# A change to a kernel

A Trainium2 kernel in Tile. Each change is traced through the code before it is run; then its result is given, and at the end why.

## The inputs

From the reference program:

~~~python
D_MODEL = 1024
BATCH = 1
SEQ = 2048
DEPTH = 1
GRID_W = 64
CTX_LEN = 256
N_MIXERS = 3
EPS = 1e-6
D_FF = -(-8 * D_MODEL // (3 * 256)) * 256
D_RNN = (4 * D_MODEL // 3) // 256 * 256
LRU_BLOCK_W = 128
LRU_BLOCKS = D_RNN // LRU_BLOCK_W
LRU_C = 8.0
CONV_W = 4
CONV_LEFT = 2
NA_HEAD_DIM = 64
NA_HEADS = D_MODEL // NA_HEAD_DIM
WIN_ROWS = 8
WIN_COLS = 16
HG_DK = 128
HG_HEADS = D_MODEL // HG_DK
HG_DV = D_MODEL // HG_HEADS
HG_CHUNK = 64
kernel_name = 'hybrid_rglru_natten_hgrn2_prefix_trunk'
_drawn_inputs = setup_inputs
def setup_inputs(seed: int = 0) -> dict:
    key = jax.random.key(seed)
    ks = iter(jax.random.split(key, 32))
    def nrm(shape, scale):
        return scale * jax.random.normal(next(ks), shape, jnp.float32)
    n_a, n_b, n_c = [len(range(kind, DEPTH, N_MIXERS)) for kind in range(N_MIXERS)]
    u = jax.random.uniform(next(ks), (n_a, 2, D_RNN), jnp.float32, 0.9, 0.999)
    s = u ** (1.0 / LRU_C)
    inp = {}
    inp['x'] = nrm((BATCH, SEQ, D_MODEL), 1.0)
    inp['c'] = nrm((BATCH, D_MODEL), 1.0)
    inp['ctx'] = nrm((BATCH, CTX_LEN, D_MODEL), 1.0)
    inp['c_ctx'] = nrm((D_MODEL,), 1.0)
    inp['mod_w'] = nrm((DEPTH, D_MODEL, 6 * D_MODEL), D_MODEL ** -0.5)
    inp['mod_b'] = nrm((DEPTH, 6 * D_MODEL), 0.02)
    inp['norm_mix_g'] = 1.0 + nrm((DEPTH, D_MODEL), 0.02)
    inp['norm_ffn_g'] = 1.0 + nrm((DEPTH, D_MODEL), 0.02)
    inp['ffn_w_gu'] = nrm((DEPTH, D_MODEL, 2 * D_FF), D_MODEL ** -0.5)
    inp['ffn_w_down'] = nrm((DEPTH, D_FF, D_MODEL), D_FF ** -0.5)
    inp['lru_w_in'] = nrm((n_a, D_MODEL, 2 * D_RNN), D_MODEL ** -0.5)
    inp['lru_conv_w'] = nrm((n_a, CONV_W, D_RNN), CONV_W ** -0.5)
    inp['lru_conv_b'] = nrm((n_a, D_RNN), 0.02)
    inp['lru_gate_w'] = nrm((n_a, 2, 2, LRU_BLOCKS, LRU_BLOCK_W, LRU_BLOCK_W), LRU_BLOCK_W ** -0.5)
    inp['lru_gate_b'] = nrm((n_a, 2, 2, D_RNN), 0.02)
    inp['lru_lambda'] = jnp.log(s) - jnp.log1p(-s)
    inp['lru_w_out'] = nrm((n_a, D_RNN, D_MODEL), D_RNN ** -0.5)
    inp['na_w_qkv'] = nrm((n_b, D_MODEL, 3 * D_MODEL), D_MODEL ** -0.5)
    inp['na_q_norm_g'] = 1.0 + nrm((n_b, NA_HEAD_DIM), 0.02)
    inp['na_k_norm_g'] = 1.0 + nrm((n_b, NA_HEAD_DIM), 0.02)
    inp['na_rpb'] = nrm((n_b, NA_HEADS, 2 * WIN_ROWS - 1, 2 * WIN_COLS - 1), 0.05)
    inp['na_w_o'] = nrm((n_b, D_MODEL, D_MODEL), D_MODEL ** -0.5)
    inp['hg_w_in'] = nrm((n_c, D_MODEL, 5 * D_MODEL), D_MODEL ** -0.5)
    inp['hg_lb_logits'] = nrm((DEPTH, D_MODEL), 0.1)
    inp['hg_norm_g'] = 1.0 + nrm((n_c, HG_DV), 0.02)
    inp['hg_w_o'] = nrm((n_c, D_MODEL, D_MODEL), D_MODEL ** -0.5)
    return inp
def setup_inputs(seed=0):
    import zlib
    import numpy as np
    out = dict(_drawn_inputs(seed))
    spreads = {}
    factors = {'ctx': 3.35, 'norm_mix_g': 3.055, 'norm_ffn_g': 8.0, 'lru_gate_b': 8.0}
    for name, (base, spread) in spreads.items():
        noise = np.random.default_rng([zlib.crc32(name.encode()), seed]).standard_normal(out[name].shape)
        drawn = base * np.exp(spread * noise) if base else spread * noise
        out[name] = __import__('jax').numpy.asarray(drawn.astype(out[name].dtype))
    for name, factor in factors.items():
        out[name] = (out[name] * factor).astype(out[name].dtype)
    return out
~~~

## The kernel

This version passes the check below. Parts that the changes do not touch are left out, as marked.

~~~python
import concourse.bass as bass
import concourse.tile as tile
from concourse import mybir
from concourse.masks import make_identity
F32 = mybir.dt.float32
F32R = mybir.dt.float32r
I32 = mybir.dt.int32
AF = mybir.ActivationFunctionType
ALU = mybir.AluOpType
PSUM = bass.MemoryType.PSUM
P = 128
D = 1024
KD = D // P
R = 1280
NB = R // P
FF = 2816
NF = FF // P
T = 2048
C = 512
NC_ = T // C
S = 2 * C
TC = 256
TX = TC + 2
EPS = 1e-6
LRU_C = 8.0
LD = 10
EV = 6
OPS = 6
RAWS = 4
WS = 9
class ByTag:
    def __init__(self, pools, groups):
        self.pool = {t: p for p, g in zip(pools, groups) for t in g}
    def tile(self, shape, dtype, *, tag, **kw):
        return self.pool[tag].tile(shape, dtype, tag=tag, **kw)
class Trunk:
    def __init__(self, tc, io):
        self.tc, self.nc, self.io = tc, tc.nc, io
        self.last_table = self.after = None
        self.manual = False
    def table(self, ins):
        if self.last_table is not None and not self.manual:
            self.behind(ins, self.last_table)
        self.last_table = ins.ins.name
        return ins
    def behind(self, ins, name):
        self.tc.add_manual_dep(
            ins.ins, name, mybir.DependencyInfo(mybir.DependencyClass.NoSync, mybir.DependencyReason.DATA),
            reason="order within a queue")
    def act(self, out, in_, func, bias=0.0, scale=1.0):
        return self.table(self.nc.scalar.activation(out, in_, func, bias=bias, scale=scale))
    def parts(self, raw, name, n=2 * C):
        nc = self.nc
        t = self.wp.tile([P, 2, n], F32R, tag="op", name=f"op_{name}", bufs=OPS)
        nc.scalar.copy(t[:, 0, :], raw)
        nc.vector.tensor_tensor(out=t[:, 1, :], in0=raw, in1=t[:, 0, :].bitcast(F32), op=ALU.subtract)
        return t
    def raw(self, src, name):
        t = self.wp.tile([P, 2 * C], F32, tag="raw", name=f"raw_{name}", bufs=RAWS)[:, : src.shape[-1]]
        dma = self.nc.sync.dma_start(t, src)
        self.last_raw = dma.ins.name
        if self.after:
            self.behind(dma, self.after)
        return t
    def unit(self, src, name, whole=False):
        with self.tc.high_priority(offset=self.w_off):
            raw = self.raw(src, name)
            t = self.parts(raw, name, src.shape[-1])
        return t if whole else (t[:, 0, :], t[:, 1, :])
    def mm3(self, ps, w, x, first, last, shared=False):
        mm = self.nc.tensor.matmul
        ins = mm(ps, w[0], x[0], start=first, stop=False, skip_group_check=shared)
        mm(ps, w[0], x[1], start=False, stop=False, skip_group_check=shared)
        mm(ps, w[1], x[0], start=False, stop=last, skip_group_check=shared)
        return ins
    def bank(self, name, n=C):
        if self.first:
            return self.pair(name)[:, :n]
        return self.pp.tile([P, C], F32, tag="ps", name=name, bufs=8)[:, :n]
    def rstd_of(self, ss, name):
        nc = self.nc
        n = ss.shape[-1]
        sm = lambda s, dt=F32: self.sp.tile([P, n], dt, tag=f"rs_{s}{n}", name=f"{name}_{s}", bufs=2)
# ... lines 84 to 88 left out
        for _ in range(3):
# ... lines 90 to 94 left out
    def spread(self, y, name):
        nc = self.nc
        n = y.shape[-1]
        diag = self.sp.tile([P, n, P], F32, tag="diag", name=f"{name}_diag", bufs=1)
        nc.vector.tensor_tensor(
            out=diag, in0=self.ident.unsqueeze(1).broadcast_to((P, n, P)),
            in1=y.unsqueeze(2).broadcast_to((P, n, P)), op=ALU.mult)
        ps = self.bank(f"{name}_bc", n * P)
        nc.tensor.matmul(ps, self.ones, diag.rearrange("p n t -> p (n t)"), start=True, stop=True)
        return ps
    def bc_sbuf(self, ps, name):
        n = ps.shape[-1]
        bc = self.sp.tile([P, C], F32, tag="bc", name=f"bc{name}", bufs=2)[:, :n]
        self.nc.scalar.copy(bc, ps)
        return bc
    def load(self, key, shape):
        t = self.cp.tile(list(shape), F32, name=f"c_{key}")
        self.nc.sync.dma_start(t, self.io[key])
        return t
    def constants(self):
        nc, cp = self.nc, self.cp
        self.ident = cp.tile([P, P], F32, name="ident")
        make_identity(nc, self.ident)
        self.ones = cp.tile([P, P], F32, name="ones")
# ... lines 119 to 121 left out
        self.g_mix = self.load("g_mix", (P, KD))
        self.lam = self.load("lam", (P, 2 * NB))
        self.sc = cp.tile([P, KD, 2], F32, name="silu_c")
        self.act(self.sc, cc, AF.Silu)
        self.mb1 = cp.tile([P, 48], F32, name="mod_b1")
        nc.vector.tensor_scalar_add(self.mb1, self.mod_b, 1.0)
    def constants_rest(self):
        cp = self.cp
        self.g_ffn = self.load("g_ffn", (P, KD))
        self.conv_w = self.load("conv_w", (P, NB, 4))
        self.conv_b = self.load("conv_b", (P, NB))
        self.gate_b = self.load("gate_b", (P, 2, 2, NB))
        self.state = cp.tile([P, 2, NB], F32, name="state")
        self.halo = cp.tile([P, NB, 4], F32, name="halo")
    def decay(self):
        nc, cp, lam = self.nc, self.cp, self.lam
        v = nc.vector
        t = lambda s: cp.tile([P, 2 * NB], F32, name=f"sp_{s}")
# ... lines 140 to 154 left out
        self.c_a = cp.tile([P, 2, NB], F32, name="c_a")
        self.c_t = cp.tile([P, 2, NB], F32, name="c_t")
        v.tensor_scalar_mul(self.c_a.rearrange("p d n -> p (d n)"), p, -LRU_C)
        v.tensor_scalar_mul(self.c_t.rearrange("p d n -> p (d n)"), p, 0.5 * LRU_C)
    def silu_row(self):
        self.sc_row = self.te.tile([P, D], F32, tag="row", name="silu_row", bufs=1)
        for q in range(2):
            row = self.spread(self.sc[:, 4 * q : 4 * q + 4, 0], f"silu{q}")
            self.nc.vector.tensor_copy(self.sc_row[:, q * C : (q + 1) * C], row)
    def mod_operands(self):
        nc = self.nc
        z = self.cp.tile([P, KD, 4], F32, name="mod_z")
        nc.vector.memset(z, 0.0)
        nc.vector.tensor_copy(z[:, :, 0:2], self.sc)
        st = self.cp.tile([P, KD, 4], F32R, name="mod_st")
        nc.vector.tensor_copy(st, z)
        nc.vector.tensor_tensor(out=st[:, :, 2:4], in0=self.sc, in1=st[:, :, 0:2].bitcast(F32), op=ALU.subtract)
        sel = self.cp.tile([P, 2], F32, name="sel")
        nc.vector.tensor_tensor(out=sel, in0=self.ident[:, 0:2], in1=self.ident[:, 2:4], op=ALU.add)
        self.mod_z, self.mod_st, self.sel = z, st, sel
    def mod_load(self, q):
        ts = []
        for half in range(2):
            t = self.hp.tile([P, KD // 2, C], F32, tag="hx", name=f"modf{q}_{half}", bufs=KD)
            self.nc.sync.dma_start(t, self.io["mod_f"][q, half])
            ts.append(t)
        return ts
    def mod_split(self, ts, q):
        return [self.parts(ts[1][:, 2 * j : 2 * j + 2, :].rearrange("p a c -> p (a c)"), f"modf{q}_{j}")
                for j in range(2)]
    def mod_quarter(self, q, ts, hl):
# ... lines 186 to 189 left out
        for k in range(4, KD):
            for w in range(2):
                x = hl[(k - 4) // 2][:, w, (k % 2) * C : (k % 2 + 1) * C]
                nc.tensor.matmul(ps, self.mod_st[:, k, :], x, start=False, stop=(k == KD - 1 and w == 1))
        rows = self.wp.tile([P, S], F32, tag="raw", name=f"mod_rows{q}", bufs=RAWS)[:4, :C]
        nc.scalar.copy(rows, ps)
# ... lines 196 to 200 left out
    def mod_apply(self, q, pc):
        v = self.nc.vector
        kb, part = (q // 2) * 4, q % 2
        ks = slice(kb, kb + 4)
        wide = lambda t: t.unsqueeze(2).broadcast_to((P, 4, 2))
        if part == 0:
            v.tensor_tensor(out=self.B[:, ks, :], in0=pc, in1=wide(self.mod_b[:, ks]), op=ALU.add)
        else:
            v.tensor_tensor(out=self.A[:, ks, :], in0=pc, in1=wide(self.mb1[:, KD + kb : KD + kb + 4]), op=ALU.add)
            v.tensor_tensor(out=self.A[:, ks, :], in0=self.A[:, ks, :], in1=wide(self.g_mix[:, ks]), op=ALU.mult)
    def mod_rest(self, m):
        nc = self.nc
        if m == 2 * KD:
            self.modv = self.cp.tile([P, 32], F32, name="modv")
        raw = self.wp.tile([P, D], F32, tag="raw", name=f"raw_mod{m}", bufs=RAWS)
        nc.sync.dma_start(raw, self.io["mod_t"][m])
        j = m - 2 * KD
        nc.vector.scalar_tensor_tensor(out=raw, in0=raw, scalar=1.0, in1=self.sc_row, op0=ALU.mult, op1=ALU.mult,
                                       accum_out=self.modv[:, j : j + 1])
        if m % KD == KD - 1:
            part = self.modv[:, j - KD + 1 : j + 1]
            nc.vector.tensor_tensor(out=part, in0=part, in1=self.mod_b[:, m - KD + 1 : m + 1], op=ALU.add)
        if m == 5 * KD - 1:
            self.A2 = self.cp.tile([P, KD], F32, name="A_ffn")
            nc.vector.scalar_tensor_tensor(out=self.A2, in0=self.modv[:, 16:24], scalar=1.0,
                                           in1=self.g_ffn, op0=ALU.add, op1=ALU.mult)
    def token_stats(self, t0, j, n, name):
        nc = self.nc
        xt = self.wp.tile([P, D], F32, tag="raw", name=f"xtok{name}{j}", bufs=RAWS)
        nc.sync.dma_start(xt, self.io["x"][t0 + j * P : t0 + (j + 1) * P])
        if j == 0:
            self.ss = self.cp.tile([P, n], F32, name=f"ss_{name}")
        nc.scalar.activation(xt, xt, AF.Square, accum_out=self.ss[:, j : j + 1])
        return self.rstd_of(self.ss, f"rstd_{name}") if j == n - 1 else None
    def column_stats(self, xs, n, name):
        nc = self.nc
        acc = self.wp.tile([P, S], F32, tag="raw", name=f"acc_{name}", bufs=RAWS)[:, :n]
        for k, x in enumerate(xs):
            if k == 0:
                nc.scalar.activation(acc, x, AF.Square)
            else:
                sq = self.wp.tile([P, S], F32, tag="raw", name=f"sq_{name}{k}", bufs=RAWS)[:, :n]
                nc.scalar.activation(sq, x, AF.Square)
                nc.vector.tensor_tensor(out=acc, in0=acc, in1=sq, op=ALU.add)
        return acc
    def context_extra(self, xc, bc):
        v = self.nc.vector
        for h, t in enumerate(xc):
            x = t[:, :, TC:]
            ks = slice(4 * h, 4 * h + 4)
            wide = lambda c: c[:, ks, 0:1].broadcast_to((P, 4, 2))
            v.tensor_tensor(out=x, in0=x, in1=bc.unsqueeze(1).broadcast_to((P, 4, 2)), op=ALU.mult)
            v.tensor_tensor(out=x, in0=x, in1=wide(self.A), op=ALU.mult)
            v.tensor_tensor(out=x, in0=x, in1=wide(self.B), op=ALU.add)
    def apply(self, items):
        v = self.nc.vector
        def scale(x, bc, a, b, h, l):
            v.scalar_tensor_tensor(out=x, in0=x, scalar=a, in1=bc, op0=ALU.mult, op1=ALU.mult)
        scale(*items[0])
        for i, (x, bc, a, b, h, l) in enumerate(items):
            self.nc.scalar.activation(h, x, AF.Identity, bias=b, scale=1.0)
            if i + 1 < len(items):
                scale(*items[i + 1])
            v.scalar_tensor_tensor(out=l, in0=x, scalar=b, in1=h.bitcast(F32), op0=ALU.add, op1=ALU.subtract)
    def apply_context(self, xc, bc):
        nc = self.nc
        ts = [self.hp.tile([P, 2, 2, TX], F32R, tag="hc", name=f"hc{j}", bufs=4) for j in range(KD // 2)]
        self.context_extra(xc, bc[:, 3 * P - 2 : 3 * P])
        for j, t in enumerate(ts):
            nc.scalar.copy(t[:, :, 0, TC:], xc[j // 2][:, 2 * j % 4 : 2 * j % 4 + 2, TC:])
        self.apply([(xc[k // 4][:, k % 4, :TC], bc[:, :TC], self.A[:, k, 1:2], self.B[:, k, 1:2],
                     ts[k // 2][:, k % 2, 0, :TC], ts[k // 2][:, k % 2, 1, :TC]) for k in range(KD)])
        for j, t in enumerate(ts):
            x = xc[j // 2][:, 2 * j % 4 : 2 * j % 4 + 2, TC:]
            nc.vector.tensor_tensor(out=t[:, :, 1, TC:], in0=x, in1=t[:, :, 0, TC:].bitcast(F32), op=ALU.subtract)
        self.hc = [(ts[k // 2][:, k % 2, 0, :], ts[k // 2][:, k % 2, 1, :]) for k in range(KD)]
    def hx_tiles(self, s):
        ts = [self.hp.tile([P, 2, S], F32R, tag="hx", name=f"hx{s}_{k}", bufs=KD) for k in range(KD)]
        return [(t[:, 0, :], t[:, 1, :]) for t in ts]
    def row_diag(self, y, name):
        n = y.shape[-1]
        t = self.wp.tile([P, S], F32, tag="raw", name=f"{name}_diag", bufs=RAWS)[:, : n * P]
        self.nc.vector.tensor_tensor(
            out=t.rearrange("p (n t) -> p n t", n=n), in0=self.ident.unsqueeze(1).broadcast_to((P, n, P)),
            in1=y.unsqueeze(2).broadcast_to((P, n, P)), op=ALU.mult)
        return t
    def row_bc(self, diag, name):
        n = diag.shape[-1]
        row = self.te.tile([P, S], F32, tag="bc1", name=f"bc{name}", bufs=1)[:, :n]
        ps = self.pair(f"{name}_bc")
        for a in range(0, n, C):
            self.nc.tensor.matmul(ps[:, a : a + C], self.ones, diag[:, a : a + C], start=True, stop=True)
        self.nc.scalar.copy(row, ps[:, :n])
        return row
    def pair(self, name):
        return self.pp.tile([P, S], F32, tag="p2", name=name, bufs=4)
    def project(self, s, ps, w, halves=(0, 1), ctx=None):
        for k in range(KD):
            ws = slice(k * P, (k + 1) * P)
            wk = (w[0][:, ws], w[1][:, ws])
            if ctx:
                mm = self.mm3(ps, wk, ctx[k], k == 0, k == KD - 1)
            for q in () if ctx else halves:
                qs = slice(q * C, (q + 1) * C)
                h, l = self.hx[s][k]
                mm = self.mm3(ps[:, qs], wk, (h[:, qs], l[:, qs]), k == 0, k == KD - 1)
        return mm
    def rec_unit(self, s, n, w):
        psc = None
        if s == 0:
            psc = self.pair(f"ps_recc_{n}")[:, :TX]
        ps = self.pair(f"ps_rec{s}_{n}")
        if s == 0:
            self.project(s, ps, w, (0,))
            self.project(s, psc, w, ctx=self.hc)
            self.project(s, ps, w, (1,))
        else:
            self.project(s, ps, w)
        return ps, psc
    def taps(self, u, ps, n, L, head):
        nc = self.nc
        cw, cb = self.conv_w[:, n], self.conv_b[:, n : n + 1]
        v = nc.vector
        if head is None:
            v.tensor_scalar(out=u[:, 0:4], in0=self.ones[:, 0:4], scalar1=cb, scalar2=None, op0=ALU.mult)
        else:
            v.tensor_copy(u[:, 0:4], head)
        nc.scalar.activation(u[:, 4 : 4 + L], ps, AF.Identity, bias=cb, scale=cw[:, 0:1])
        for i in range(1, 4):
            part = u[:, 4 - i : 4 - i + L]
            v.scalar_tensor_tensor(out=part, in0=ps, scalar=cw[:, i : i + 1], in1=part, op0=ALU.mult, op1=ALU.add)
    def u_parts(self, t, u):
        self.nc.scalar.copy(t[:, 0, :], u)
        self.nc.vector.tensor_tensor(out=t[:, 1, :], in0=u, in1=t[:, 0, :].bitcast(F32), op=ALU.subtract)
        return t
    def conv(self, s, n, ps, psc):
        v = self.nc.vector
        U = dict(s=s, n=n)
        if s == 0:
            uc = self.tp.tile([P, TC + 4], F32, tag="uc", name=f"uc_{n}", bufs=3)
            self.taps(uc, psc[:, :TC], n, TC, None)
            U["uc"] = uc[:, 2 : 2 + TC]
        u = self.te.tile([P, S + 4], F32, tag="u", name=f"u{s}_{n}", bufs=2)
        self.taps(u, ps, n, S, None if s == 0 else self.halo[:, n, :])
        if s == 0:
            last = u[:, S + 1 : S + 2]
            v.scalar_tensor_tensor(out=last, in0=psc[:, TC : TC + 1], scalar=self.conv_w[:, n, 3:4], in1=last,
                                   op0=ALU.mult, op1=ALU.add)
            v.tensor_copy(self.halo[:, n, :], u[:, S : S + 4])
        U["u"] = u[:, 2 : 2 + S]
        return U
    def conv_parts(self, U):
        s, n = U["s"], U["n"]
        if s == 0:
            cu = self.tp.tile([P, 2, TC], F32R, tag="cu", name=f"cu_{n}", bufs=2)
            U["cp"] = self.u_parts(cu, U["uc"])
        hl = self.wp.tile([P, 2, S], F32R, tag="op", name=f"uhl{s}_{n}", bufs=OPS)
        U["p"] = self.u_parts(hl, U["u"])
    def gate_unit(self, s, n, w):
        ps = self.pair(f"ps_gate{s}_{n}")
        self.project(s, ps, w)
        return ps
    def gate_out(self, s, n, ps):
        nc = self.nc
        if s == 1:
            g = self.hp.tile([P, S], F32, tag="hc", name=f"g{s}_{n}", bufs=4)
            self.act(g, ps, AF.Gelu_apprx_tanh)
            self.gel[n] = g
        else:
            g = self.wtile(f"g{s}_{n}")
            nc.scalar.copy(g, ps)
            nc.sync.dma_start(self.d_g[n], g)
    def wtile(self, name):
        return self.tp.tile([P, S], F32, tag="w", name=name, bufs=WS)
    def ctile(self, name):
        return self.tp.tile([P, 2, TC], F32, tag="cw", name=name, bufs=4)
    def z_unit(self, U, gw):
        nc = self.nc
        s, n = U["s"], U["n"]
        part = lambda t, a, b: (t[:, 0, a:b], t[:, 1, a:b])
        wg = lambda d, q: part(gw, (2 * d + q) * P, (2 * d + q + 1) * P)
        bias = lambda d, q: self.gate_b[:, d, q, n : n + 1]
        U["r"], U["i"] = [], []
        if s == 0:
            rc, ic = self.ctile(f"rc{n}"), self.ctile(f"ic{n}")
            psc = self.pair(f"ps_zc{n}").rearrange("p (d q t) -> p d q t", d=2, q=2)
            for d in range(2):
                for q in (1, 0):
                    self.mm3(psc[:, d, q, :], wg(d, q), part(U["cp"], 0, TC), q == 1, q == 0, shared=True)
            for d in range(2):
                for q, dst in ((1, ic), (0, rc)):
                    self.act(dst[:, d, :], psc[:, d, q, :], AF.Sigmoid, bias=bias(d, q))
            U["rc"], U["ic"] = rc, ic
        for d in range(2):
            r, i = self.wtile(f"r{s}_{n}_{d}"), self.wtile(f"i{s}_{n}_{d}")
            for q, dst in ((1, i), (0, r)):
                ps = self.pair(f"ps_z{s}_{n}_{d}{q}")
                for h in range(2):
                    self.mm3(ps[:, h * C : (h + 1) * C], wg(d, q), part(U["p"], h * C, (h + 1) * C), True, True)
                self.act(dst, ps, AF.Sigmoid, bias=bias(d, q))
            U["r"].append(r)
            U["i"].append(i)
    def z_inputs(self, U):
        nc = self.nc
        s, n = U["s"], U["n"]
        if s == 0:
            uc = U["uc"].unsqueeze(1).broadcast_to((P, 2, TC))
            nc.vector.tensor_tensor(out=U["ic"], in0=U["ic"], in1=uc, op=ALU.mult)
        for d in range(2):
            nc.vector.tensor_tensor(out=U["i"][d], in0=U["i"][d], in1=U["u"], op=ALU.mult)
        if s == 0:
            nc.sync.dma_start(self.d_ab[n][:, 0], U["r"][1])
            nc.sync.dma_start(self.d_ab[n][:, 1], U["i"][1])
    def scan_exp(self, U):
        s, n = U["s"], U["n"]
        ca, ct = (lambda d: self.c_a[:, d, n : n + 1]), (lambda d: self.c_t[:, d, n : n + 1])
        if s == 0:
            U["ac"] = self.ctile(f"ac{n}")
            for d in range(2):
                self.act(U["ac"][:, d, :], U["rc"][:, d, :], AF.Exp, scale=ca(d))
                self.act(U["rc"][:, d, :], U["rc"][:, d, :], AF.Tanh, scale=ct(d))
        U["a"] = [self.wtile(f"a{s}_{n}_{d}") for d in range(1 + s)]
        for d, a in enumerate(U["a"]):
            self.act(a, U["r"][d], AF.Exp, scale=ca(d))
            self.act(U["r"][d], U["r"][d], AF.Tanh, scale=ct(d))
    def scan_root(self, U):
        if U["s"] == 0:
            self.act(U["rc"], U["rc"], AF.Sqrt)
        for d in range(len(U["a"])):
            self.act(U["r"][d], U["r"][d], AF.Sqrt)
    def inflow(self, a, r, i):
        v = self.nc.vector
        v.scalar_tensor_tensor(out=r, in0=a, scalar=1.0, in1=r, op0=ALU.add, op1=ALU.mult)
        v.tensor_tensor(out=r, in0=r, in1=i, op=ALU.mult)
    def scan_context(self, U):
        v = self.nc.vector
        n, a, r, i = U["n"], U["ac"], U["rc"], U["ic"]
        self.inflow(a, r, i)
        for d in range(2):
            step = 1 - 2 * d
            v.tensor_tensor_scan(out=i[:, d, ::step], data0=a[:, d, ::step], data1=r[:, d, ::step], initial=0.0,
                                 op0=ALU.mult, op1=ALU.add)
            end = (TC - 1) * (1 - d)
            v.tensor_copy(self.state[:, d, n : n + 1], i[:, d, end : end + 1])
    def scan(self, U, d):
        nc = self.nc
        v = nc.vector
        s, n, a, r, i = U["s"], U["n"], U["a"][d], U["r"][d], U["i"][d]
        self.inflow(a, r, i)
        step, st = 1 - 2 * d, self.state[:, d, n : n + 1]
        v.tensor_tensor_scan(out=i[:, ::step], data0=a[:, ::step], data1=r[:, ::step], initial=st,
                             op0=ALU.mult, op1=ALU.add)
        if s == 0 or d == 1:
            end = (S - 1) * (1 - d)
            v.tensor_copy(st, i[:, end : end + 1])
        if s == 0:
            nc.sync.dma_start(self.d_hf[n], i)
    def rg_unit(self, n):
        nc = self.nc
        (f, b), g = self.rec.pop(n), self.gel.pop(n)
        nc.vector.tensor_tensor(out=f, in0=f, in1=b, op=ALU.add)
        nc.vector.tensor_tensor(out=f, in0=f, in1=g, op=ALU.mult)
        for q in range(2):
            nc.sync.dma_start(self.d_rg[2 + q][n // 2][:, n % 2, :], f[:, q * C : (q + 1) * C])
    def sweep1(self):
        nc, io = self.nc, self.io
        self.d_g = [self.dp.tile([P, S], F32, name=f"d_g{n}") for n in range(NB)]
        self.d_hf = [self.dp.tile([P, S], F32, name=f"d_hf{n}") for n in range(NB)]
        self.d_ab = [self.dp.tile([P, 2, S], F32, name=f"d_ab{n}") for n in range(NB)]
        self.d_rg = [[self.dp.tile([P, 2, C], F32, name=f"d_rg{c}_{n}") for n in range(NB // 2)] for c in range(NC_)]
        self.d_act = [[self.dp.tile([P, 2, C], F32, name=f"d_act{c}_{f}") for f in range(NF // 2)] for c in range(NC_)]
        self.d_x1 = [self.dp.tile([P, KD, C], F32, name=f"d_x1{c}") for c in range(NC_)]
        self.rec, self.gel, self.hx = {}, {}, {}
        blocks = [(s, n) for s in range(2) for n in range(NB)]
        order = {mybir.EngineType.PE, mybir.EngineType.Activation, mybir.EngineType.DVE}
        with self.tc.manual_schedule(engines=order):
            self.manual = True
            self.w_off = 0
            W, U0 = self.begin(blocks)
            self.w_off = 150
            self.blocks(blocks, W, U0)
            self.manual = False
    def fetch(self, W, kind, blocks, m):
        if m < len(blocks):
            src = self.io[dict(r="w_rec", g="w_gate", z="gate_w")[kind]][blocks[m][1]]
            W[kind, m] = self.unit(src, f"{kind}{m}", whole=kind == "z")
    def begin(self, blocks):
        nc, io = self.nc, self.io
        W = {}
        self.constants()
        mod = {0: self.mod_load(0)}
        xc = []
        for h in range(2):
            t = self.te.tile([P, 4, TX], F32, tag="u", name=f"xc{h}", bufs=2)
            nc.sync.dma_start(t, io["ctx_t"][:, 4 * h : 4 * h + 4, :])
            xc.append(t)
        mod[1] = self.mod_load(1)
        x0 = [self.wtile(f"x0_{k}") for k in range(KD)]
        for k in range(KD):
            nc.sync.dma_start(x0[k][:, :C], io["x_t"][0][:, k, :C])
        self.A = self.cp.tile([P, KD, 2], F32, name="A_mix")
        self.B = self.cp.tile([P, KD, 2], F32, name="B_mix")
        raw_r = self.raw(io["w_rec"][0], "r0")
        mod[2] = self.mod_load(2)
        mod[3] = self.mod_load(3)
        self.constants_rest()
        a, b = (lambda k: self.A[:, k, 0:1]), (lambda k: self.B[:, k, 0:1])
        first, second = slice(0, C), slice(C, S)
        self.mod_operands()
        self.silu_row()
        pm, hl = {}, {}
        hl[0] = self.mod_split(mod[0], 0)
        pm[0] = self.mod_quarter(0, mod[0], hl[0])
        acc = [self.column_stats([xc[k // 4][:, k % 4, :] for k in range(KD)], TX, "c")]
        hl[1] = self.mod_split(mod[1], 1)
        pm[1] = self.mod_quarter(1, mod[1], hl[1])
        self.decay()
        for q in range(2):
            self.mod_apply(q, pm[q])
        acc.append(self.column_stats([x0[k][:, :C] for k in range(KD)], C, "x"))
        ss = self.bank("ss_a")[:, :7]
        for i, (s, t0) in enumerate([(0, 0), (0, P), (0, TX - P)] + [(1, j * P) for j in range(4)]):
            nc.tensor.matmul(ss[:, i : i + 1], acc[s][:, t0 : t0 + P], self.ones[:, :1],
                             start=(i == 0), stop=(i == 6), skip_group_check=True)
        y = self.rstd_of(ss, "rstd_a")
        W["r", 0] = self.parts(raw_r, "r0")
        hl[2] = self.mod_split(mod[2], 2)
        diag = self.row_diag(y[:, 3:], "n1_0")
        pm[2] = self.mod_quarter(2, mod[2], hl[2])
        bc0 = self.row_bc(diag, "n1_0")
        bcc = self.bc_sbuf(self.spread(y[:, :3], "n1_c"), "n1_c")
        hx = self.hx[0] = self.hx_tiles(0)
        item = lambda k, cols, bc: (x0[k][:, cols], bc, a(k), b(k), hx[k][0][:, cols], hx[k][1][:, cols])
        self.apply([item(k, first, bc0) for k in range(4)])
        hl[3] = self.mod_split(mod[3], 3)
        pm[3] = self.mod_quarter(3, mod[3], hl[3])
        for q in (2, 3):
            self.mod_apply(q, pm[q])
        for k in range(4):
            y = self.token_stats(C, k, 4, "b")
        self.apply([item(k, first, bc0) for k in range(4, KD)])
        for k in range(KD):
            nc.sync.dma_start(x0[k][:, second], io["x_t"][0][:, k, second])
        self.fetch(W, "g", blocks, 0)
        t = W.pop(("r", 0))
        wr, wg = (t[:, 0, :], t[:, 1, :]), W.pop(("g", 0))
        pr, pg = self.pair("ps_rec0_0"), self.pair("ps_gate0_0")
        self.project(0, pr, wr, (0,))
        diag = self.row_diag(y, "n1_1")
        self.project(0, pg, wg, (0,))
        bc1 = self.row_bc(diag, "n1_1")
        self.apply_context(xc, bcc)
        psc = self.pair("ps_recc_0")[:, :TX]
        self.project(0, psc, wr, ctx=self.hc)
        self.apply([item(k, second, bc1) for k in range(KD)])
        self.project(0, pr, wr, (1,))
        self.project(0, pg, wg, (1,))
        self.fetch(W, "r", blocks, 1)
        U0 = self.conv(0, 0, pr, psc)
        self.conv_parts(U0)
        self.gate_out(0, 0, pg)
        return W, U0
    def blocks(self, blocks, W, U0):
        nc = self.nc
        M = len(blocks)
        rest = list(range(2 * KD, 6 * KD))
        U = {0: U0}
        turn = NB - 2
        def fetch(kind, m):
            self.fetch(W, kind, blocks, m)
        def modulation(n):
            for _ in range(n):
                if rest:
                    self.mod_rest(rest.pop(0))
        def rec(m):
            ps, psc = self.rec_unit(*blocks[m], W.pop(("r", m)))
            U[m] = self.conv(*blocks[m], ps, psc)
        def gate(m):
            return self.gate_unit(*blocks[m], W.pop(("g", m)))
        def z(m):
            self.z_unit(U[m], W.pop(("z", m)))
        for m in range(M + 1):
            p = m - 1 if m > 0 else None
            fetch("z", m)
            fetch("r", m + 2)
            if m == turn:
                diag = self.row_diag(y, "n1_2")
            else:
                modulation(2)
            if p is not None:
                self.scan_exp(U[p])
            if m + 1 < M and m + 1 != NB:
                rec(m + 1)
            if m == turn:
                row = self.row_bc(diag, "n1_2")
                xr = [self.hp.tile([P, S], F32, tag="hc", name=f"xr{k}", bufs=4) for k in range(4)]
                for k in range(4):
                    nc.sync.dma_start(xr[k], self.io["x_t"][1][:, k, :])
            if p is not None:
                self.scan_root(U[p])
                if U[p]["s"] == 0:
                    self.scan_context(U[p])
                self.scan(U[p], 0)
            if m != turn:
                modulation(2)
            if m + 1 < M and m + 1 != NB:
                self.conv_parts(U[m + 1])
            fetch("g", m + 1)
            if m < S // P:
                y = self.token_stats(S, m, S // P, "n")
            if p is not None and U[p]["s"] == 1:
                self.scan(U[p], 1)
                self.rec[U[p]["n"]] = U[p]["i"]
                self.rg_unit(U[p]["n"])
            if p is not None:
                del U[p]
            if m == turn:
                self.turn(gate, m, blocks, row, xr)
                z(m)
                self.z_inputs(U[m])
            elif m == turn + 1:
                z(m)
                self.z_inputs(U[m])
                rec(m + 1)
                self.conv_parts(U[m + 1])
            elif m < M:
                if m > 0:
                    self.gate_out(*blocks[m], gate(m))
                z(m)
                self.z_inputs(U[m])
    def turn(self, gate, m, blocks, row, xr):
        nc = self.nc
        v = nc.vector
        pg = gate(m)
        for k in range(4, KD):
            t = self.wtile(f"xr{k}")
            nc.sync.dma_start(t, self.io["x_t"][1][:, k, :])
            xr.append(t)
        scale = lambda k: v.scalar_tensor_tensor(
            out=xr[k], in0=xr[k], scalar=self.A[:, k, 0:1], in1=row, op0=ALU.mult, op1=ALU.mult)
        for k in range(4):
            scale(k)
        self.gate_out(*blocks[m], pg)
        pg = gate(m + 1)
        hx = self.hx[1] = self.hx_tiles(1)
        for k in range(KD):
            h, l = hx[k]
            b = self.B[:, k, 0:1]
            nc.scalar.activation(h, xr[k], AF.Identity, bias=b, scale=1.0)
            v.scalar_tensor_tensor(out=l, in0=xr[k], scalar=b, in1=h.bitcast(F32), op0=ALU.add, op1=ALU.subtract)
            if k + 4 < KD:
                scale(k + 4)
        self.gate_out(*blocks[m + 1], pg)
    def back_load(self, c, n):
        nc = self.nc
        cs = slice(c * C, (c + 1) * C)
        t = {k: self.tile2("ld", f"{k}{c}_{n}") for k in ("br", "bi", "bh", "bg", "ba")}
        srcs = (self.d_ab[n][:, 0], self.d_ab[n][:, 1], self.d_hf[n], self.d_g[n])
        for k, src in zip(("br", "bi", "bh", "bg"), srcs):
            self.behind(nc.sync.dma_start(t[k], src[:, cs]), self.last_raw)
        return t
    def back_units(self, c, ns):
        units = [(n, self.back_load(c, n)) for n in ns]
        for step in range(3):
            self.back_tables(units, step)
        self.back(c, units)
    def back_tables(self, units, step):
        act = self.act
        for n, t in units:
            if step == 0:
                act(t["bg"], t["bg"], AF.Gelu_apprx_tanh)
            elif step == 1:
                act(t["ba"], t["br"], AF.Exp, scale=self.c_a[:, 1, n : n + 1])
                act(t["br"], t["br"], AF.Tanh, scale=self.c_t[:, 1, n : n + 1])
            else:
                act(t["br"], t["br"], AF.Sqrt)
    def back(self, c, units):
        nc = self.nc
        for n, t in units:
            a, r, i, hf, g = (t[k] for k in ("ba", "br", "bi", "bh", "bg"))
            nc.vector.scalar_tensor_tensor(out=r, in0=a, scalar=1.0, in1=r, op0=ALU.add, op1=ALU.mult)
            nc.vector.tensor_tensor(out=r, in0=r, in1=i, op=ALU.mult)
            st = self.state[:, 1, n : n + 1]
            nc.vector.tensor_tensor_scan(out=i[:, ::-1], data0=a[:, ::-1], data1=r[:, ::-1],
                                         initial=st, op0=ALU.mult, op1=ALU.add)
            if c > 0:
                nc.vector.tensor_copy(st, i[:, 0:1])
            nc.vector.tensor_tensor(out=hf, in0=hf, in1=i, op=ALU.add)
            nc.vector.tensor_tensor(out=hf, in0=hf, in1=g, op=ALU.mult)
            nc.sync.dma_start(self.d_rg[c][n // 2][:, n % 2, :], hf)
    def rg_last(self, n, g):
        nc = self.nc
        t = self.rec.get(n)
        if t is None:
            t = self.te.tile([P, C], F32, tag="xr", name=f"rec_{n}", bufs=3)
            nc.sync.dma_start(t, self.d_rec[n])
        nc.vector.tensor_tensor(out=g, in0=t, in1=g, op=ALU.mult)
        nc.sync.dma_start(self.d_rg[NC_ - 1][n // 2][:, n % 2, :], g)
    def tile2(self, tag, name):
        return self.tp.tile([P, C], F32, tag=tag, name=name, bufs=dict(ld=LD, e=EV, acc=2)[tag])
    def rows(self, ps, w_src, x_srcs, name, after=None):
        m = len(w_src)
        for j in range(m):
            w = self.unit(w_src[j], f"w{name}_{j}")
            for q, x_src in enumerate(x_srcs):
                x = self.unit(x_src[j].rearrange("p a t -> p (a t)"), f"x{name}_{j}_{q}")
                for i in range(4):
                    for a in range(2):
                        ws, xs = slice(a * C + i * P, a * C + (i + 1) * P), slice(a * C, (a + 1) * C)
                        self.mm3(ps[q][i], (w[0][:, ws], w[1][:, ws]), (x[0][:, xs], x[1][:, xs]),
                                 j == a == 0, j == m - 1 and a == 1)
            if after:
                after(j)
    def w_out(self, s):
        nc = self.nc
        acc = [self.tile2("acc", f"acc{c}") for c in s]
        for dg in range(2):
            ps = [[self.bank(f"ps_wo{c}_{dg}{i}") for i in range(4)] for c in s]
            self.rows(ps, [self.io["w_out"][dg, j] for j in range(NB // 2)], [self.d_rg[c] for c in s], f"o{s[0]}_{dg}")
            for q, c in enumerate(s):
                for i in range(4):
                    d = 4 * dg + i
                    x1 = self.tile2("ld", f"x1_{c}_{d}")
                    nc.sync.dma_start(x1, self.io["x_t"][c // 2][:, d, (c % 2) * C : (c % 2 + 1) * C])
                    nc.vector.scalar_tensor_tensor(out=x1, in0=ps[q][i], scalar=self.modv[:, d : d + 1], in1=x1,
                                                   op0=ALU.mult, op1=ALU.add)
                    nc.sync.dma_start(self.d_x1[c][:, d, :], x1)
                    if d == 0:
                        nc.scalar.activation(acc[q], x1, AF.Square)
                    else:
                        sq = self.tile2("e", f"sq{c}_{d}")
                        nc.scalar.activation(sq, x1, AF.Square)
                        nc.vector.tensor_tensor(out=acc[q], in0=acc[q], in1=sq, op=ALU.add)
        return acc
    def norm2_bc(self, c, acc):
        nc = self.nc
        n = C // P
        ps = self.bank(f"ss_ps{c}")[:, :n]
        for j in range(n):
            nc.tensor.matmul(ps[:, j : j + 1], acc[:, j * P : (j + 1) * P], self.ones[:, :1],
                             start=(j == 0), stop=(j == n - 1), skip_group_check=True)
        y = self.rstd_of(ps, f"rstd2_{c}")
        return self.bc_sbuf(self.spread(y, f"n2_{c}"), f"n2_{c}")
    def combos(self, s, k, bc):
        nc = self.nc
        v = nc.vector
        sh = lambda j: self.modv[:, 8 + j : 9 + j]
        if k == 0:
            self.shd = self.cp.tile([P, 4], F32, name=f"shd{s[0]}")
            v.tensor_tensor(out=self.shd, in0=self.modv[:, 12:16], in1=self.modv[:, 8:12], op=ALU.subtract)
        x = {}
        for r in range(2):
            for q in range(2):
                j = k + 4 * r
                t = self.tile2("ld", f"x1n_{s[q]}_{j}")
                nc.sync.dma_start(t, self.d_x1[s[q]][:, j, :])
                v.scalar_tensor_tensor(out=t, in0=t, scalar=self.A2[:, j : j + 1], in1=bc[q],
                                       op0=ALU.mult, op1=ALU.mult)
                x[r, q] = t
        T = []
        def part(i, src, bias=None):
            t = self.hp.tile([P, 2, C], F32R, tag="T", name=f"T{s[0]}_{k}_{i}", bufs=28)
            h, l = t[:, 0, :], t[:, 1, :]
            if bias is None:
                nc.scalar.copy(h, src)
                v.tensor_tensor(out=l, in0=src, in1=h.bitcast(F32), op=ALU.subtract)
            else:
                nc.scalar.activation(h, src, AF.Identity, bias=bias, scale=1.0)
                v.scalar_tensor_tensor(out=l, in0=src, scalar=bias, in1=h.bitcast(F32),
                                       op0=ALU.add, op1=ALU.subtract)
            T.append(t)
# ... lines 772 to 786 left out
    def up_weights(self, s, f):
        v = self.nc.vector
        tag = f"{s[0]}_{f}"
        with self.tc.high_priority(offset=self.w_off):
            a = self.raw(self.io["gu"][f, 0], f"ga{tag}")
            b = self.raw(self.io["gu"][f, 1], f"gb{tag}")
            sums = self.wp.tile([P, 2 * C], F32, tag="raw", name=f"s12_{tag}", bufs=RAWS)
            s4 = self.wp.tile([P, C], F32, tag="raw", name=f"s4_{tag}", bufs=RAWS)
# ... lines 795 to 804 left out
    def up(self, s, T, hook):
        nc = self.nc
        v = nc.vector
        def product(ps, A, i, first):
            for k in range(4):
                ks = slice(k * P, (k + 1) * P)
                x = T[k][i]
                self.mm3(ps, (A[i][0][:, ks], A[i][1][:, ks]), (x[:, 0, :], x[:, 1, :]),
                         first and k == 0, k == 3, shared=True)
        def add(t, ps):
            v.tensor_tensor(out=t, in0=ps, in1=t, op=ALU.add)
        A, banks = {}, {}
        def begin(f):
            A[f] = self.up_weights(s, f)
            banks[f] = self.bank(f"ps_be{s[0]}_{f}")
            product(banks[f], A[f], 0, True)
# ... lines 821 to 849 left out
    def down(self, c, after=None):
        nc, io = self.nc, self.io
        for dg in range(2):
            ps = [self.bank(f"ps_dn{c}_{dg}{i}") for i in range(4)]
            self.rows([ps], [io["down"][dg, j] for j in range(NF // 2)], [self.d_act[c]], f"d{c}_{dg}",
                      (lambda j: after(dg, j)) if after else None)
            for i in range(4):
                d = 4 * dg + i
# ... lines 858 to 862 left out
    def sweep2(self):
        supers = [(c, c - 1) for c in range(NC_ - 1, 0, -2)]
        bc, T = {}, {}
        def prepare(s, k):
            T.setdefault(s, {})[k] = self.combos(s, k, [bc[c] for c in s])
# ... lines 868 to 870 left out
        for k in range(4):
            prepare(s, k)
        todo = [(c, m) for c in supers[1] for m in range(NB // 2)]
        def beside_up(f):
            if f % 2 == 0 and todo:
                c, m = todo.pop(0)
                self.back_units(c, (2 * m, 2 * m + 1))
# ... lines 878 to 880 left out
        def beside_down(dg, j):
            if dg == 0 and j in (1, 2):
                bc[s2[j - 1]] = self.norm2_bc(s2[j - 1], accs[j - 1])
            step = dg * (NF // 2) + j
            if step >= 4 and step % 4 == 0 and step // 4 <= 4:
                prepare(s2, step // 4 - 1)
        self.down(s[0], beside_down)
# ... lines 888 to 891 left out
    def run(self):
        tc = self.tc
        with (
            tc.tile_pool(name="cp", bufs=1) as self.cp,
            tc.tile_pool(name="sp", bufs=2) as self.sp,
            tc.tile_pool(name="dp", bufs=1, space=bass.MemoryType.DRAM) as self.dp,
            tc.tile_pool(name="wp", bufs=1) as self.wp,
        ):
            with (
                tc.tile_pool(name="pp1", bufs=1, space=PSUM) as self.pp,
                tc.tile_pool(name="s1a", bufs=1) as pa,
                tc.tile_pool(name="s1b", bufs=1) as pb,
                tc.tile_pool(name="s1c", bufs=1) as pc,
            ):
                groups = (("hx",), ("hc", "w", "cw", "cu", "uc"), ("u", "row", "bc1"))
                self.te = self.tp = self.hp = ByTag((pa, pb, pc), groups)
                self.first = True
                self.w_off = 0
                self.sweep1()
            self.w_off = 200
            with (
                tc.tile_pool(name="pp2", bufs=1, space=PSUM, reuse_waits="tile") as self.pp,
                tc.tile_pool(name="T", bufs=1, reuse_waits="tile") as self.hp,
                tc.tile_pool(name="t2", bufs=1, reuse_waits="tile") as self.tp,
# ... lines 916 to 918 left out
def kernel(**inputs):
# ... lines 920 to 929 left out
    def wrow(a):
        m = a.shape[0] // P
        return a.reshape(m // 2, 2, P, 2, C).transpose(3, 0, 2, 1, 4).reshape(2, m // 2, P, 2 * C)
    arrays = {
        "x": x,
        "x_t": tm(x, S),
        "ctx_t": np.concatenate([tm(v["ctx"][0], TC)[0], tm(x, S)[1][:, :, :2]], axis=2),
        "cc": np.stack([cols(v["c"][0]), cols(v["c_ctx"])], axis=2),
        "mod_f": v["mod_w"][0][:, : 2 * D].reshape(2, KD // 2, P, 2, 2, C).transpose(4, 3, 0, 2, 1, 5)
# ... lines 939 to 944 left out
        "w_rec": wcol(w_in[:, R:]),
        "gate_w": v["lru_gate_w"][0].transpose(2, 3, 0, 1, 4).reshape(NB, P, 4 * P),
        "conv_w": v["lru_conv_w"][0].reshape(4, NB, P).transpose(2, 1, 0),
        "conv_b": cols(v["lru_conv_b"][0]),
        "gate_b": v["lru_gate_b"][0].reshape(2, 2, NB, P).transpose(3, 0, 1, 2),
        "lam": cols(v["lru_lambda"][0].reshape(-1)),
        "w_out": wrow(v["lru_w_out"][0]),
# ... lines 952 to 956 left out
    io = {k: nc.dram_tensor(f"in_{k}", a.shape, F32, kind="ExternalInput").ap() for k, a in arrays.items()}
    io["out"] = nc.dram_tensor("out_t", (NC_, P, KD, C), F32, kind="ExternalOutput").ap()
# ... lines 959 to 964 left out
~~~

## The check

Each version is built for the chip and then run in the instruction-level simulator with its race detector on. The run must end, and the outputs must be finite and agree with the reference within bounds. A version can fail by a data race, a semaphore race, a deadlock, NaN or inf, wrong values, a read of memory that it has not written, or a refusal by the build. The simulator fills memory that was never written with NaN and refuses most reads of bytes that still belong to an earlier tile. Tile gives a tile its slot at its first write; tiles of one tag take their slots in the order in which the code first writes them, while other ready work may be reordered; a deadlock over slots is found when the kernel is built. The race detector takes semaphore waits and drains, with what follows from them, as order. Queue order serves between TensorE's matmuls and transposes, except in the row-tile case below; on another engine it does not order a compute instruction's write after an earlier compute instruction's read, whatever the distance. It also counts as data races, when nothing orders them, two engines on one PSUM bank and 32-partition quadrant, reads included; two matmuls from different row tiles of one tiling mode into one bank and quadrant; and two Pool instructions in which different Q7 cores both read or both write the same 16 partitions, the cores being counted from each operand's start partition. A wait on an engine's compute instruction covers its earlier compute instructions. Most reads of SBUF or PSUM bytes last written under another tensor's name are refused, padding included.

## Change 1, to the kernel above

~~~diff
--- before.py
+++ after.py
@@ -415,11 +415,15 @@
         s, n = U["s"], U["n"]
         ca, ct = (lambda d: self.c_a[:, d, n : n + 1]), (lambda d: self.c_t[:, d, n : n + 1])
         if s == 0:
-            U["ac"] = self.ctile(f"ac{n}")
+            U["ac"] = self.ctile(f"ac{n}") if n != NB - 2 else self.wp.tile(
+                [P, 2, TC], F32, tag="raw", name=f"ac{n}", bufs=RAWS)
             for d in range(2):
                 self.act(U["ac"][:, d, :], U["rc"][:, d, :], AF.Exp, scale=ca(d))
                 self.act(U["rc"][:, d, :], U["rc"][:, d, :], AF.Tanh, scale=ct(d))
-        U["a"] = [self.wtile(f"a{s}_{n}_{d}") for d in range(1 + s)]
+        if s == 0:
+            U["a"] = [self.wtile(f"a{s}_{n}")]
+        else:
+            U["a"] = [self.hp.tile([P, S], F32, tag="hc", name=f"a{s}_{n}_{d}", bufs=4) for d in range(2)]
         for d, a in enumerate(U["a"]):
             self.act(a, U["r"][d], AF.Exp, scale=ca(d))
             self.act(U["r"][d], U["r"][d], AF.Tanh, scale=ct(d))
@@ -581,15 +585,22 @@
             self.z_unit(U[m], W.pop(("z", m)))
         for m in range(M + 1):
             p = m - 1 if m > 0 else None
-            fetch("z", m)
-            fetch("r", m + 2)
+            if m in (turn + 1, M - 1):
+                z(m)
+                self.z_inputs(U[m])
+            else:
+                fetch("z", m)
             if m == turn:
+                fetch("g", m + 1)
                 diag = self.row_diag(y, "n1_2")
             else:
+                if m == turn + 1:
+                    fetch("r", m + 1)
+                fetch("r", m + 2)
                 modulation(2)
             if p is not None:
                 self.scan_exp(U[p])
-            if m + 1 < M and m + 1 != NB:
+            if m + 1 < M:
                 rec(m + 1)
             if m == turn:
                 row = self.row_bc(diag, "n1_2")
@@ -603,9 +614,12 @@
                 self.scan(U[p], 0)
             if m != turn:
                 modulation(2)
-            if m + 1 < M and m + 1 != NB:
+            if m + 1 < M:
                 self.conv_parts(U[m + 1])
-            fetch("g", m + 1)
+            if m in (turn, M - 2):
+                fetch("z", m + 1)
+            if m != turn:
+                fetch("g", m + 1)
             if m < S // P:
                 y = self.token_stats(S, m, S // P, "n")
             if p is not None and U[p]["s"] == 1:
@@ -618,12 +632,9 @@
                 self.turn(gate, m, blocks, row, xr)
                 z(m)
                 self.z_inputs(U[m])
-            elif m == turn + 1:
-                z(m)
-                self.z_inputs(U[m])
-                rec(m + 1)
-                self.conv_parts(U[m + 1])
-            elif m < M:
+            elif m == M - 1:
+                self.gate_out(*blocks[m], gate(m))
+            elif m < M and m != turn + 1:
                 if m > 0:
                     self.gate_out(*blocks[m], gate(m))
                 z(m)
~~~

### Trace

1. Hunks in order.
 - `scan_exp`, first part: for s=0, n=8 (`NB - 2`), `ac` leaves tag "cw" (4 slots) for tag "raw" (`RAWS` = 4) in `wp`, shape [128, 2, 256] F32.
 - `scan_exp`, second part: for s=1 the two `a` tiles leave "w" (`WS` = 9) for "hc" (4 slots). For s=0 the one `a` stays in "w".
 - `blocks`, top of loop: for m=9 and m=19, `z`/`z_inputs` run first instead of `fetch("z", m)`. At m=8 `fetch("g", 9)` comes early and `r` 10 is not fetched. At m=9 `r` 10 and `r` 11 are fetched. `rec(m + 1)` loses its `!= NB` exception.
 - `blocks`, middle: `conv_parts` loses the same exception. `z` 9 and `z` 19 are fetched at m=8 and m=18. `g` is skipped at m=8.
 - `blocks`, end: the m=9 tail is removed, m=19 keeps only its gate, and m=9 is excluded from the generic tail.

2. Are all weights present when popped? M=20, turn=8. Generic trip m=1: z1 and r3 are fetched, `rec(2)` pops r2 (fetched at m=0), g2 is fetched, and gate(1) pops g1. At m=7: z7, r9, g8.
 At m=8: z8 and g9; `rec(9)` pops r9; z9 is fetched; `turn` pops g8 and g9; z(8) pops z8. At m=9: z(9) pops z9; r10 and r11 are fetched; `rec(10)` pops r10; g10 is fetched. At m=10: z10 and r12; `rec(11)` pops r11; gate(10) and z(10).
 At m=18: z18; `rec(19)` pops r19 (from m=17); z19 and g19; gate(18) and z(18). At m=19: z(19), then gate(19). At m=20 every fetch fails `m < len(blocks)`. Each key is set once and popped once.

3. Does any moved step read what is not yet made? z(9) reads `U["p"]` and `U["cp"]` of block 9, made by `conv_parts(U[9])` at m=8. `rec(10)` at m=9 projects `self.hx[1]`, written in `turn` at m=8. Its `conv` reads `self.halo[:, 0, :]`, written by `conv` of block 0.
 gate(19) puts `gel[9]` at the end of m=19, and `rg_unit(9)` pops it at m=20. `rg_unit(8)` at m=19 pops the entry made at m=18. `y`, used by `row_diag` at m=8, comes from `token_stats` at m=7, where j == n - 1. All defined.

4. Tag "op", 6 slots: PE, ACT and DVE follow code order under `manual_schedule`, so the live count in code order decides. Each generic trip starts with 3: r(m+1), uhl(m), g(m). z and r(m+2) make 5, `rec` frees one, uhl and g make 6, and gate and z leave 3.
 m=8 starts with r9, uhl8, g8. z8 and g9 make 5; `rec(9)` leaves 4; uhl9 and z9 make 6; `turn` with z(8) frees g8, g9, z8, uhl8 and leaves 2. m=9: z(9) leaves 0; r10 and r11 make 2; `rec(10)` leaves 1; uhl10 and g10 make 3, the usual starting count.
 m=18: r19, uhl18, g18, then z18 (4); `rec(19)` (3); uhl19, z19, g19 (6). Gate and z leave 3, and m=19 only frees. The maximum is exactly 6, and a seventh is never wanted.

5. Tag "cw", 4 slots, with z(9) ahead of the scan of block 8. At m=9, ic8, rc8, ic9, rc9 are all live. A fifth `ac8` could only get a slot when `scan_context(8)` ends, and that reads `ac8`. This would be a cycle, but `n != NB - 2` sends exactly block 8's tile to "raw". Block 9's `ac` is written at m=10, after `scan_context(8)` at m=9 has freed rc8 and ic8. Block 7's `ac` was released at m=8. No cycle in "cw".

6. Does `ac8` jam "raw"? Code order there is r10, r11, ac8, g10, z10, r12. `rest` holds `range(16, 48)`, 32 entries; trips 0 to 7 take 4 each, so `modulation` adds nothing from m=8 on, and `token_stats` ends at m=7. The raws of r10 and r11 are freed by their `parts`, which stand before `ac8` on ACT and DVE.
 `ac8` is freed by `scan_context(8)`, and between it and that release no raw is wanted. The fetches run under `high_priority`; could g10, z10 and r12 take slots before `ac8`? Tiles of one tag are first written in code order, so they cannot overtake it. The n1_2 diagonal is held from `row_diag` to `row_bc` with only `rec(9)` and `scan_exp(7)` between, where `ac7` is still a "cw" tile.

7. Tag "hc", 4 slots. The four context tiles are last read in `rec(9)` at m=8. xr0 to xr3 follow and end in `turn`. g10 is written at m=10. At m=11 `scan_exp(10)` writes a0 and a1: 3 live. `scan(…, 0)`, `scan(…, 1)` and `rg_unit` release all three before g11 in the same trip.
 At m=19 g18, a18_0, a18_1 are live, released before `gate_out` of block 19. At m=20: g19 plus two. Never over 4. A slot must hold 2·2·258·4 = 4128 B for the context tiles; the new tiles are 4096 B and are read only over the columns written by `self.act(a, …)`.

8. Tag "w", 9 slots. At m=9: r and i of block 8, direction 0 (2 live; direction 1 leaves through the DMAs to `d_ab`), then four of block 9, then `a8`: 7, or 9 if block 8's two stores lag. The xr and g tiles of `turn` precede and have reader instructions ahead of these. With strictly rotating slots `a8` would replace g9, whose store needs only itself.
 At m=19: four of block 18 and four of block 19 make 8; the two `a` tiles that would have made 10 are in "hc". Other s=1 trips hold four before the next four. No wait circle.

9. Tags "u", "uc", "cu" and PSUM "p2". u8 and u9 are live at m=8. z_inputs(9) precedes `rec(10)` in the new order, so u9 is readable before u10 is wanted, and two slots suffice. "uc" holds at most blocks 8 and 9, "cu" likewise. Each pair in "p2" is consumed soon after its product; at most `ps` and `psc` are pending with the `row_bc` pair, within 4. The matmul groups themselves are unaltered, so zero regions and row tiles stay as they were.

10. Values and races. Does z_inputs(9) before `scan_exp(8)` mix data? Blocks 8 and 9 have separate tiles, and `state` is indexed by n. Block 10 scans with `state[:, 0, 0]` left by block 0, at m=11. `d_ab[9]` stores `U["r"][1]`, which s=0 never turns into a Tanh, since `U["a"]` has length 1. The new operands are SBUF F32 on ACT and DVE starting at partition 0, and Tile places the waits. `last_raw` becomes g19 rather than z19, both earlier than `back_load`. Names such as `a0_9` and `a1_0_0` are distinct.

11. Left out, among others: the last lines of run and lines of sweep2; no "hc", "raw" or "op" use of the changed loop depends on them in print.

12. Weighing: the riskiest access is `ac8` in "raw" while z(9) fills "cw"; code-order first writes and `scan_context(8)` standing before g10's fetch close it. Next is "op" at exactly 6 at m=8 and m=18. No fault was found, so the forecast is a pass, with the remaining risk in slot deadlock at the build.

Verdict before the run: it passes the check (chance of passing: 85 in 100).

### Result

The version passed the check. It also gave the right result on a Trainium2 chip.

## Why change 1 passed

A near version deadlocked:

~~~text
DeadlockException: Deadlock detected!
Tile ac8_3229 (needed by I-3230, InstActivation from kernel.py::51) is waiting for a slot of tag 'cw' of pool 's1b' (bufs=4); all of that tag's slots are held by ic8_3100, ic9_3160, rc8_3099, rc9_3159.
Tile raw_z11_3496 (needed by I-3497, InstDMACopy from kernel.py::60) is waiting for a slot of tag 'raw' of pool 'wp' (bufs=4); all of that tag's slots are held by raw_g10_3308, raw_g11_3402, raw_r12_3318, raw_z10_3313.
If the tiles on a line above must be live at the same time, raise bufs= for their tag or give some of them another tag.
  line 969, in kernel: with tile.TileContext(nc, schedule_with_timeline_sim=True) as tc:
~~~

From that version to this one:

~~~diff
--- before.py
+++ after.py
@@ -416,5 +416,6 @@
         ca, ct = (lambda d: self.c_a[:, d, n : n + 1]), (lambda d: self.c_t[:, d, n : n + 1])
         if s == 0:
-            U["ac"] = self.ctile(f"ac{n}")
+            U["ac"] = self.ctile(f"ac{n}") if n != NB - 2 else self.wp.tile(
+                [P, 2, TC], F32, tag="raw", name=f"ac{n}", bufs=RAWS)
             for d in range(2):
                 self.act(U["ac"][:, d, :], U["rc"][:, d, :], AF.Exp, scale=ca(d))
~~~

The tight place is tag "cw", with 4 slots, in trip m=9. The change puts `z(m)` for block 9 before `self.scan_exp(U[p])` for block 8, so ic8, rc8, ic9 and rc9 are all live when block 8's `ac` is first written. `scan_exp` reads rc8, and `scan_context` reads ac8, rc8 and ic8, so none of block 8's slots can come free before ac8 exists. Block 9's two tiles wait for their own scan, which comes a trip later.

The near version lacked only the `n != NB - 2` branch. Its message names exactly this: ac8 waits for "cw", whose slots "are held by ic8_3100, ic9_3160, rc8_3099, rc9_3159". Its second line, raw_z11 waiting on "raw", is likely a consequence: weight loads ran ahead while ACT and DVE stood behind ac8.

Here ac8 takes a "raw" slot instead. It fits there because r10 and r11 are split by `parts` before it in the manual order, `modulation` and `token_stats` have ended, and the later raws come behind ac8 in first-write order. `scan_context` of block 8 then releases it. The deciding rule, first writes in code order into `bufs` slots, is the stated Tile behaviour; the message confirms the count.

The trace in hindsight. The forecast was right. Step 5 decided it: four live "cw" tiles, a fifth that only its own reader could free, and the `n != NB - 2` branch that moves it; the near run prints the same four holders. Step 6 closed the follow-on question of "raw".

The count in step 8 holds: "7, or 9 if block 8's two stores lag". The two late-stored tiles are r and i of direction 1, so before `a8` there are 2 + 4, or 4 + 4, and with `a8` 7 or 9; the figures agree, and "would have made 10" stands for 4 + 4 + 2 at m=19 and also holds.

The pass settles the doubts on "op" at 6 and on "hc". Step 11 sets aside left-out lines.

To carry over. When a change moves one block's gate products ahead of the previous block's scan, count the live tiles of each tag at the moment the scan's own new tile is first written, and check that some held slot can be freed without that tile.
